# A change to a kernel

A Trainium2 kernel in Tile for eight cores. Each change is traced through the code before it is run; then its result is given, and at the end why.

## The inputs

From the reference program:

~~~python
D_MODEL = 1024
BATCH = 1
SEQ = 1024
DEPTH = 1
ATT_HEADS = 8
ATT_KV_HEADS = 2
ATT_HEAD_DIM = 64
ATT_WIDTH = ATT_HEADS * ATT_HEAD_DIM
WINDOW = 128
ATT_BLOCK = 128
N_BUCKETS = 32
MAX_DISTANCE = 128
ML_HEADS = 4
ML_DQK = 64
ML_DV = 128
ML_WIDTH = ML_HEADS * ML_DV
ML_CHUNK = 64
CONV_K = 4
D_MIX = ATT_WIDTH + ML_WIDTH
IN_SPLITS = [ATT_WIDTH, ATT_KV_HEADS * ATT_HEAD_DIM, ATT_KV_HEADS * ATT_HEAD_DIM,
             ML_HEADS * ML_DQK, ML_HEADS * ML_DQK, ML_WIDTH, ML_WIDTH, ML_HEADS, ML_HEADS]
N_IN = sum(IN_SPLITS)
SPLIT_POINTS = [int(v) for v in np.cumsum(IN_SPLITS)[:-1]]
N_GROUPS = 4
EXPERTS_PER_GROUP = 4
N_EXPERTS = N_GROUPS * EXPERTS_PER_GROUP
TOP_K = 2
D_FF_EXPERT = 512
EPS = 1e-6
kernel_name = "hymba_swa_mlstm_hier_moe"
_drawn_inputs = setup_float32
def setup_float32(seed: int = 0) -> dict:
    key = jax.random.key(0)
    ks = jax.random.split(key, 20)
    f32 = jnp.float32
    nrm = lambda k, shape, s: jax.random.normal(k, shape, f32) * s
    gate_b = jnp.concatenate([
        nrm(ks[9], (DEPTH, ML_HEADS), 0.1),
        jnp.linspace(3.0, 6.0, ML_HEADS, dtype=f32)[None, :] + nrm(ks[10], (DEPTH, ML_HEADS), 0.1)], axis=-1)
    return {
        "x": nrm(ks[0], (BATCH, SEQ, D_MODEL), 1.0),
        "rel_bias": nrm(ks[1], (N_BUCKETS, ATT_HEADS), 0.5),
        "norm_mix_g": 1.0 + nrm(ks[2], (DEPTH, D_MODEL), 0.02),
        "w_in": nrm(ks[3], (DEPTH, D_MODEL, N_IN), D_MODEL ** -0.5),
        "q_norm_g": 1.0 + nrm(ks[4], (DEPTH, ATT_HEAD_DIM), 0.02),
        "k_norm_g": 1.0 + nrm(ks[5], (DEPTH, ATT_HEAD_DIM), 0.02),
        "attn_sink": nrm(ks[6], (DEPTH, ATT_HEADS), 0.5),
        "conv_w": nrm(ks[7], (DEPTH, CONV_K, 2 * ML_HEADS * ML_DQK), CONV_K ** -0.5),
        "conv_b": nrm(ks[8], (DEPTH, 2 * ML_HEADS * ML_DQK), 0.02),
        "gate_b": gate_b,
        "mlstm_norm_g": 1.0 + nrm(ks[11], (DEPTH, ML_WIDTH), 0.02),
        "w_out": nrm(ks[12], (DEPTH, D_MIX, D_MODEL), D_MIX ** -0.5),
        "norm_ffn_g": 1.0 + nrm(ks[13], (DEPTH, D_MODEL), 0.02),
        "w_router_group": nrm(ks[14], (DEPTH, D_MODEL, N_GROUPS), D_MODEL ** -0.5),
        "b_router_group": nrm(ks[15], (DEPTH, N_GROUPS), 0.01),
        "w_router_expert": nrm(ks[16], (DEPTH, D_MODEL, N_EXPERTS), D_MODEL ** -0.5),
        "b_router_expert": nrm(ks[17], (DEPTH, N_EXPERTS), 0.01),
        "w_gate": nrm(ks[18], (DEPTH, N_EXPERTS, D_MODEL, D_FF_EXPERT), D_MODEL ** -0.5),
        "w_up": nrm(jax.random.fold_in(ks[18], 1), (DEPTH, N_EXPERTS, D_MODEL, D_FF_EXPERT), D_MODEL ** -0.5),
        "w_down": nrm(ks[19], (DEPTH, N_EXPERTS, D_FF_EXPERT, D_MODEL), D_FF_EXPERT ** -0.5),
    }
def setup_float32(seed=0):
    import zlib
    import numpy as np
    out = dict(_drawn_inputs(seed))
    spreads = {}
    factors = {'q_norm_g': 6.43,
     'k_norm_g': 6.996,
     'attn_sink': 64.0,
     'conv_b': 2.866,
     'mlstm_norm_g': 10.103,
     'b_router_group': 62.3,
     'b_router_expert': 14.593,
     'norm_ffn_g': 3.235}
    for name, (base, spread) in spreads.items():
        noise = np.random.default_rng([zlib.crc32(name.encode()), seed]).standard_normal(out[name].shape)
        drawn = base * np.exp(spread * noise) if base else spread * noise
        out[name] = __import__('jax').numpy.asarray(drawn.astype(out[name].dtype))
    for name, factor in factors.items():
        out[name] = (out[name] * factor).astype(out[name].dtype)
    return out
def setup_inputs():
    return {k: jnp.asarray(v).astype(jnp.bfloat16) for k, v in setup_float32(0).items()}
~~~

## The kernel

This version passes the check below. Parts that the changes do not touch are left out, as marked.

~~~python
import math
from contextlib import ExitStack
import ml_dtypes
import numpy as np
import concourse.bass as bass
from concourse import mybir
from concourse.replica_groups import get_cc_xor_peer_info
ACT = mybir.ActivationFunctionType
ALU = mybir.AluOpType
AX = mybir.AxisListType
BF = mybir.dt.bfloat16
F32 = mybir.dt.float32
I32 = mybir.dt.int32
U32 = mybir.dt.uint32
GROUPS = [list(range(8))]
NEG = -1.0e30
EPS = 1e-6
CAP = 256
def input_shard_spec():
    return {}
def _consts():
    p = np.arange(128)
    big = np.concatenate([np.eye(128), np.eye(128)[::-1], (p[:, None] < p[None, :]).astype(np.float64)], 1)
    small = np.zeros((4, 768), np.float32)
    for h in range(4):
        small[h, h * 128:h * 128 + 128] = -1.0
    for i in range(2):
        small[2 * i, 512 + i * 128:512 + i * 128 + 64] = 1.0
        small[2 * i + 1, 512 + i * 128 + 64:512 + i * 128 + 128] = 1.0
    return big.astype(ml_dtypes.bfloat16), small
def _bucket_onehot():
# ... lines 32 to 34 left out
    for i in range(384):
        d = int(dist[i])
        if 0 <= d < 128:
            if d < 16:
                b = d
            else:
                b = 16 + int(np.float32(np.log(np.float32(d) / np.float32(16)) / math.log(8.0)) * np.float32(16))
                b = min(b, 31)
            oh[b, i] = 1.0
    msk = np.where((dist >= 0) & (dist < 128), 0.0, NEG).astype(np.float32)
    return oh, np.broadcast_to(msk[None], (8, 384)).astype(np.float32)
def kernel(tc, ins, outs):
    nc = tc.nc
    out = outs[0]
    V, A, P, S, T = nc.vector, nc.scalar, nc.gpsimd, nc.sync, nc.tensor
# ... lines 50 to 55 left out
    for c in range(8):
        pc[c, :, :8] = (np.arange(8) < c).astype(np.float32)[None]
        pc[c, :, 8] = 1.0 if c > 0 else 0.0
        pc[c, :, 9] = 0.0 if c > 0 else NEG
    pctab = nc.inline_tensor(pc, name="pctab")
    gr_d = nc.dram_tensor("gr_d", [8, 384], BF)
    t_all = nc.dram_tensor("t_all", [1024, 1024], BF)
    zb = [nc.dram_tensor(f"zb{i}", [1024, 512], BF) for i in range(2)]
# ... lines 64 to 68 left out
    ):
        stk = ExitStack()
        sp = stk.enter_context(tc.sbuf_pool(name="ph1", bufs=1))
# ... lines 72 to 74 left out
            def __init__(self, eng):
                self.eng = eng
            def __getattr__(self, name):
                f = getattr(self.eng, name)
                if not hold[0] or not callable(f):
                    return f
                def g(*a, **k):
                    i_ = f(*a, **k)
                    if isinstance(i_, bass.BassInstruction):
                        tc.keep_in_program_order(i_)
                    return i_
                return g
        V, A, P, T = (Kept(e) for e in (nc.vector, nc.scalar, nc.gpsimd, nc.tensor))
        S = Kept(nc.sync)
        W = wp.tile([128, 8, 2312], BF, name="W")
        win = ins["w_in"][0].rearrange("(k p) n -> p k n", p=128)
        def ldw(a, b):
            return S.dma_start(out=W[:, :, a:b], in_=win[:, :, a:b])
        def after(i_, j_, sync=False):
            tc.add_manual_dep(i_.ins, j_.ins.name, mybir.DependencyInfo(mybir.DependencyClass.Sync if sync else mybir.DependencyClass.NoSync, mybir.DependencyReason.DATA), reason="order")
        hold[0] = True
        xr = gp.tile([128, 2, 1024], BF, name="xr")
        S.dma_start(out=xr[:, 1, :], in_=ins["x"][0, bass.ds(pid * 128, 128), :])
# ... lines 98 to 100 left out
        pcs = cp.tile([128, 12], F32, name="pcs")
        S.dma_start(out=pcs[:], in_=pctab[bass.ds(pid, 1), :, :].rearrange("o p f -> (o p) f"))
        ldw(1280, 1792)
        prm = cp.tile([8, 128], BF, name="prm")
        A.dma_start(out=prm[:], in_=ins["norm_mix_g"][0, :].rearrange("(k p) -> k p", p=128))
        cst = cp.tile([128, 384], BF, name="cst")
        A.dma_start(out=cst[:], in_=ctab[:, :])
        rb = cp.tile([32, 8], BF, name="rb")
        A.dma_start(out=rb[:], in_=ins["rel_bias"][:, :])
        ohs = cp.tile([32, 768], BF, name="ohs")
        A.dma_start(out=ohs[:], in_=ohtab[:, :])
        prc = cp.tile([22, 128], BF, name="prc")
        P.dma_start(out=prc[0:16, :], in_=ins["conv_w"][0].rearrange("j (m p) -> (j m) p", p=128))
        P.dma_start(out=prc[16:20, :], in_=ins["conv_b"][0, :].rearrange("(m p) -> m p", p=128))
        gbr = cp.tile([128, 8], BF, name="gbr")
# ... lines 116 to 118 left out
        mh = cp.tile([128, 12], F32, name="mh")
        gs0 = cp.tile([128, 1], F32, name="gs0")
        V.memset(mh[:], -0.5)
        A.activation(gs0[:], mh[:, 0:1], ACT.Exp)
        zero = cp.tile([128, 128], BF, name="zero")
        V.memset(zero[:], 0.0)
        ones = cp.tile([128, 128], F32, name="ones")
        V.memset(ones[:], 1.0)
        onb = cp.tile([128, 128], BF, name="onb")
        V.memset(onb[:], 1.0)
        e064 = cp.tile([128, 256], F32, name="e064")
# ... lines 130 to 132 left out
        sml = cp.tile([128, 768], F32, name="sml")
        V.memset(sml[:], 0.0)
        zt = cp.tile([128, 1024], BF, name="zt")
        V.memset(zt[:], 0.0)
        gt = sp.tile([128, 128], F32, name="gt")
        V.memset(gt[:], 0.0)
        S.dma_start(out=sml[0:4, :], in_=stab[:, :])
        vm = sp.tile([128, 4, 129], F32, name="vm")
        V.memset(vm[:, :, 128:129], 1.0)
        ux = sp.tile([128, 2, 132], F32, name="ux")
        V.memset(ux[:, :, 131:132], 0.0)
        mskT = cp.tile([128, 128], BF, name="mskT")
        P.affine_select(out=mskT[:], in_=zero[:], pattern=[[1, 128]], compare_op=ALU.is_ge, fill=NEG, base=0, channel_multiplier=-1)
        idb = cst[:, 0:128]
        flip = cst[:, 128:256]
        psn = [0]
        def ps(shape, dt=F32, tag="a", bufs=2):
            psn[0] += 1
            return pb.tile(shape, dt, name=f"ps{psn[0]}", tag=tag, bufs=bufs)
        def rsqrt_a(dst, src, scale):
            V.tensor_scalar(dst, src, scale, EPS, op0=ALU.mult, op1=ALU.add)
        def rsqrt_b(dst):
            P.tensor_tensor(dst, dst, mh[:, 0:dst.shape[1]], op=ALU.pow)
        def rsqrt(dst, src, scale):
            rsqrt_a(dst, src, scale)
            rsqrt_b(dst)
        def busy(n):
            pw = ps([128, 384], tag="s", bufs=4)
            for _ in range(n):
                T.matmul(pw[:], lhsT=idb, rhs=cst[:], start=True, stop=True)
        pp_ = ps([128, 8], BF, tag="a")
        T.transpose(pp_[:], prm[:], idb[0:8, 0:8])
        ngx = cp.tile([128, 8], F32, name="ngx")
        V.tensor_copy(ngx[:], pp_[:])
        ssx = sp.tile([128, 2], F32, name="ssx")
        rx = sp.tile([128, 2], F32, name="rx")
        junk = gp.tile([128, 1024], BF, name="junk")
        hi = sp.tile([128, 8, 256], BF, name="hi")
        lo = sp.tile([128, 8, 256], BF, name="lo")
        idft = cp.tile([128, 128], F32, name="idft")
        idf = idft[:]
        tri = cp.tile([128, 128], F32, name="tri")
        px = {}
        for b in (1, 0):
            for kk in range(2):
                px[b, kk] = ps([128, 4, 128], BF, tag="s", bufs=4)
                for k in range(4):
                    T.transpose(px[b, kk][:, k, :], xr[:, b, (kk * 4 + k) * 128:(kk * 4 + k + 1) * 128], idb)
        xg = {}
        def x_g(b, kk):
            xg[b, kk] = sp.tile([128, 4, 128], F32, name="xg", bufs=2)
            V.tensor_tensor(xg[b, kk][:], px[b, kk][:], ngx[:, kk * 4:kk * 4 + 4].unsqueeze(2).to_broadcast([128, 4, 128]), op=ALU.mult)
            A.activation(hi[:, kk * 4:kk * 4 + 4, b * 128:b * 128 + 128], xg[b, kk][:], ACT.Copy)
        def x_lo(b, kk):
            d_ = (slice(None), slice(kk * 4, kk * 4 + 4), slice(b * 128, b * 128 + 128))
            V.tensor_tensor(lo[d_], xg[b, kk][:], hi[d_], op=ALU.subtract)
# ... lines 189 to 199 left out
        grp = ps([8, 384], tag="a")
        T.matmul(grp[:], lhsT=rb[:], rhs=ohs[:, 0:384], start=True, stop=True)
        grs = cp.tile([8, 384], BF, name="grs")
        V.tensor_tensor(grs[:], grp[:], ohs[0:8, 384:768], op=ALU.add)
# ... lines 204 to 207 left out
        bias = cp.tile([128, 8, 256], BF, name="bias")
        S.dma_start(out=bias[:], in_=bass.AP(tensor=gr_d, offset=0, ap=[[1, 128], [384, 8], [1, 256]]))
        busy(4)
        def projT(pst, c0, m, toks):
            n = 0
            for k in range(8):
                for h in (hi, lo):
                    T.matmul(pst, lhsT=W[:, k, c0:c0 + m], rhs=h[:, k, toks], start=(n == 0), stop=(n == 15))
                    n += 1
        def projR(pst, c0, w, b, ks=range(8)):
            for k in ks:
                for h in (hi, lo):
                    T.matmul(pst, lhsT=h[:, k, b * 128:b * 128 + 128], rhs=W[:, k, c0:c0 + w], start=(k == 0 and h is hi), stop=(k == 7 and h is lo))
        pg = ps([128, 8], tag="b")
        projR(pg[:], 2304, 8, 1)
        busy(4)
        V.tensor_copy(idft[:], idb)
        gp8 = sp.tile([128, 8], F32, name="gp8")
        V.scalar_tensor_tensor(gp8[:], pg[:], rx[:, 1:2], gbr[:], op0=ALU.mult, op1=ALU.add)
        af = sp.tile([128, 4], F32, name="af")
        V.scalar_tensor_tensor(af[:], gp8[:, 4:8], -1.0, gp8[:, 4:8], op0=ALU.mult, op1=ALU.max)
        A.activation(af[:], af[:], ACT.Exp, scale=-1.0)
        A.activation(af[:], af[:], ACT.Ln, bias=1.0)
        A.activation(gs0[:], af[:, 0:1], ACT.Tanh)
        rsqrt(rx[:, 0:1], ssx[:, 0:1], 1.0 / 1024)
        V.tensor_tensor(tri[:], idb, cst[:, 256:384], op=ALU.add)
        pp2 = ps([128, 22], BF, tag="a")
        T.transpose(pp2[:], prc[:], idb[0:22, 0:22])
        par = cp.tile([128, 22], F32, name="par")
        V.tensor_copy(par[:], pp2[:])
        gg = cp.tile([128, 1], F32, name="gg")
        V.scalar_tensor_tensor(gg[:], par[:, 20:21], 0.125, par[:, 21:22], op0=ALU.mult, op1=ALU.mult)
        dg = sp.tile([128, 131], F32, name="dg")
        V.tensor_scalar(dg[:, 3:131], idf, rx[:, 1:2], None, op0=ALU.mult)
        V.tensor_scalar(dg[:, 0:3], idf[:, 125:128], rx[:, 0:1], pcs[:, 8:9], op0=ALU.mult, op1=ALU.mult)
        nlf = sp.tile([128, 4], F32, name="nlf")
        V.scalar_tensor_tensor(nlf[:], gp8[:, 4:8], 0.0, af[:], op0=ALU.min, op1=ALU.subtract)
        V.tensor_scalar(nlf[:], nlf[:], -1.0, None, op0=ALU.mult)
        qk = sp.tile([128, 4, 131], F32, name="qk")
        cv = sp.tile([128, 4, 128], F32, name="cv")
        en = sp.tile([128, 4, 128], F32, name="en")
        qkT = sp.tile([128, 4, 128], F32, name="qkT")
        halo = slice(125, 256)
        def conv_a(mm):
            pq = ps([128, 2, 131], tag="b")
            for m2 in range(2):
                projT(pq[:, m2, :], 768 + (mm * 2 + m2) * 128, 128, halo)
            return pq
        def conv_b(mm, pq, act):
            sl = slice(mm * 2, mm * 2 + 2)
            V.tensor_tensor(qk[:, sl, :], pq[:], rbc[:].unsqueeze(1).to_broadcast([128, 2, 131]), op=ALU.mult)
            for m in (mm * 2, mm * 2 + 1):
                if act:
                    A.activation(cv[:, m, :], qk[:, m, 0:128], ACT.Identity, scale=par[:, m:m + 1], bias=par[:, 16 + m:17 + m])
                else:
                    V.tensor_scalar(cv[:, m, :], qk[:, m, 0:128], par[:, m:m + 1], par[:, 16 + m:17 + m], op0=ALU.mult, op1=ALU.add)
        def conv_c(mm, js):
            for j in js:
                for m in (mm * 2, mm * 2 + 1):
                    wj = par[:, j * 4 + m:1 + j * 4 + m]
                    V.scalar_tensor_tensor(cv[:, m, :], qk[:, m, j:j + 128], wj, cv[:, m, :], op0=ALU.mult, op1=ALU.add)
        def conv_d(mm):
            sl = slice(mm * 2, mm * 2 + 2)
            A.activation(en[:, sl, :], cv[:, sl, :], ACT.Tanh, scale=0.5)
            V.scalar_tensor_tensor(qkT[:, sl, :], en[:, sl, :], 1.0, cv[:, sl, :], op0=ALU.add, op1=ALU.mult)
        pqk = conv_a(1)
        prb = ps([128, 131], tag="a")
        T.matmul(prb[:], lhsT=ones[:], rhs=dg[:], start=True, stop=True)
        rbc = sp.tile([128, 131], F32, name="rbc")
        V.tensor_copy(rbc[:], prb[:])
        pv = ps([128, 512], tag="b")
        projR(pv[:], 1280, 512, 1, range(0, 4))
        pnf = ps([128, 4], tag="a")
        T.matmul(pnf[:], lhsT=tri[:], rhs=nlf[:], start=True, stop=True)
        pat_ = ps([4, 132], tag="a")
        T.matmul(pat_[:, 0:128], lhsT=gp8[:, 0:4], rhs=idf, start=True, stop=False)
        T.matmul(pat_[:, 0:128], lhsT=nlf[:], rhs=tri[:], start=False, stop=True)
        T.matmul(pat_[:, 128:129], lhsT=nlf[:], rhs=ones[:, 0:1], start=True, stop=True)
        projR(pv[:], 1280, 512, 1, range(4, 8))
        apT = sp.tile([4, 132], F32, name="apT")
        nF = sp.tile([128, 4], F32, name="nF")
        ap_ = sp.tile([128, 4], F32, name="ap_")
        agr = sp.tile([4, 2], F32, name="agr")
        mloc = sp.tile([128, 4], F32, name="mloc")
        wsx = sp.tile([128, 4], F32, name="wsx")
# ... lines 293 to 297 left out
        A.activation(en[:, 2:4, :], cv[:, 2:4, :], ACT.Tanh, scale=0.5)
        V.tensor_tensor_scan(gt[0:4, :], ones[0:4, :], apT[:, 0:128], NEG, op0=ALU.mult, op1=ALU.max)
        V.tensor_copy(nF[:], pnf[:])
        V.scalar_tensor_tensor(qkT[:, 2:4, :], en[:, 2:4, :], 1.0, cv[:, 2:4, :], op0=ALU.add, op1=ALU.mult)
# ... lines 302 to 306 left out
        qkr = sp.tile([128, 12, 64], F32, name="qkr")
        vhi = sp.tile([128, 2, 128], BF, name="vhi")
        vlo = sp.tile([128, 2, 128], BF, name="vlo")
        def kv_out(b, pkv):
            A.activation(qkr[:, 8 + 2 * b:10 + 2 * b, :], pkv[:, 0:128].rearrange("p (h d) -> p h d", h=2), ACT.Copy, scale=rx[:, b:b + 1])
            A.activation(vhi[:, b, :], pkv[:, 128:256], ACT.Copy, scale=rx[:, b:b + 1])
            V.scalar_tensor_tensor(vlo[:, b, :], pkv[:, 128:256], rx[:, b:b + 1], vhi[:, b, :], op0=ALU.mult, op1=ALU.subtract)
        pgt = ps([128, 64], tag="a")
        T.matmul(pgt[:], lhsT=gt[:], rhs=idf[:, 0:64], start=True, stop=True)
        pk = ps([128, 2, 128], tag="a")
        for i in range(2):
# ... lines 318 to 322 left out
        kw = sp.tile([128, 4, 64], F32, name="kw")
# ... lines 324 to 326 left out
        for i in range(2):
            for h2 in range(2):
                h = 2 * i + h2
                T.matmul(pu[h2 * 64:h2 * 64 + 64, i, 0:129], lhsT=kw[:, h, :], rhs=vm[:, h, :], start=True, stop=True)
        pa = ps([128, 2, 2], tag="a")
        for i in range(2):
            T.matmul(pa[:, i, :], lhsT=sml[0:4, 512 + i * 128:640 + i * 128], rhs=agr[:], start=True, stop=True)
        u_i = A.activation(ux[:, :, 0:129], pu[:, :, 0:129], ACT.Copy)
        V.tensor_copy(ux[:, :, 129:131], pa[:])
        projR(pkv1[:], 512, 256, 1, range(4, 8))
        uall = sp.tile([128, 8, 264], F32, name="uall")
        with tc.collective(replica_groups=GROUPS, shared_outs=[uall[:]], sems=1) as cc:
            (rs,) = cc.sems
            inc = cc.remote_dma_broadcast_einops(uall[:], ux[:].rearrange("p a b -> p (a b)"), remote_sem=rs, repeat="R p f -> S p R f")
            cc.wait_inc(rs, inc, acquire=[uall[:]])
        kv_out(1, pkv1)
        pkv0 = ps([128, 256], tag="b")
        projR(pkv0[:], 512, 256, 0)
        kv_out(0, pkv0)
        mg = cp.tile([128, 512], BF, name="mg")
        S.dma_start(out=mg[:], in_=ins["mlstm_norm_g"][0:1, :].to_broadcast([128, 512]))
        after(ldw(1792, 2304), u_i, True)
        WO = wp.tile([128, 8, 1024], BF, name="WO")
        wo = ins["w_out"][0].rearrange("(k p) n -> p k n", p=128)
        S.dma_start(out=WO[:, 4:8, :], in_=wo[:, 4:8, :])
        sink = cp.tile([128, 8], BF, name="sink")
        S.dma_start(out=sink[:], in_=ins["attn_sink"][0:1, :].to_broadcast([128, 8]))
        S.dma_start(out=WO[:, 0:4, :], in_=wo[:, 0:4, :])
        fg = cp.tile([128, 1024], BF, name="fg")
        S.dma_start(out=fg[:], in_=ins["norm_ffn_g"][0:1, :].to_broadcast([128, 1024]))
        rbias = cp.tile([128, 20], BF, name="rbias")
        S.dma_start(out=rbias[:, 0:4], in_=ins["b_router_group"][0:1, :].to_broadcast([128, 4]))
        S.dma_start(out=rbias[:, 4:20], in_=ins["b_router_expert"][0:1, :].to_broadcast([128, 16]))
        wr = cp.tile([128, 8, 20], BF, name="wr")
        S.dma_start(out=wr[:, :, 0:4], in_=ins["w_router_group"][0].rearrange("(k p) n -> p k n", p=128))
        last = [None, S.dma_start(out=wr[:, :, 4:20], in_=ins["w_router_expert"][0].rearrange("(k p) n -> p k n", p=128))]
        def paced(**kw):
            i_ = S.dma_start(**kw)
            if last[-2] is not None:
                after(i_, last[-2], True)
            last.append(i_)
        WG, WU, WD = [], [], []
        for e in range(2):
            g = wp.tile([128, 8, 512], BF, name=f"wg{e}")
            u = wp.tile([128, 8, 512], BF, name=f"wu{e}")
            d = wp.tile([128, 4, 1024], BF, name=f"wd{e}")
            for t_, n_ in ((g, "w_gate"), (u, "w_up"), (d, "w_down")):
                src = ins[n_][0, bass.ds(pid + 8 * e, 1), :, :].rearrange("o (k p) n -> p (o k) n", p=128)
                kn = t_.shape[1] // 2
                for hf in range(2):
                    paced(out=t_[:, hf * kn:hf * kn + kn, :], in_=src[:, hf * kn:hf * kn + kn, :])
            WG.append(g), WU.append(u), WD.append(d)
        for zz in zb:
            for a in range(4):
                paced(out=zz[a * 256:a * 256 + 256, :].rearrange("(p a) d -> p (a d)", a=2), in_=zt[:])
        sq = sp.tile([128, 12, 64], F32, name="sq")
        ssq = sp.tile([128, 12], F32, name="ssq")
        qT = sp.tile([128, 4, 128], F32, name="qT")
        kT = sp.tile([128, 256], F32, name="kT")
        def norm_a(hs):
            V.reduce_sum(ssq[:, hs], sq[:, hs, :], axis=AX.X)
            rsqrt(ssq[:, hs], ssq[:, hs], 1.0 / 64)
        def norm_b(hs):
            V.tensor_tensor(qkr[:, hs, :], qkr[:, hs, :], ssq[:, hs].unsqueeze(2).to_broadcast([128, 4, 64]), op=ALU.mult)
# ... lines 391 to 405 left out
        gm = sp.tile([128, 2, 8], F32, name="gm")
        V.tensor_tensor(gm[:], ua[:, :, :, 130], pcs[:, 0:8].unsqueeze(1).to_broadcast([128, 2, 8]), op=ALU.mult)
        pf = sp.tile([128, 2, 8], F32, name="pf")
        for i in range(2):
            V.tensor_tensor_scan(pf[:, i, :], ones[:, 0:8], gm[:, i, :], 0.0, op0=ALU.mult, op1=ALU.add)
        tot = sp.tile([128, 2], F32, name="tot")
        V.tensor_copy(tot[:], pf[:, :, 7])
        val = sp.tile([128, 2, 8], F32, name="val")
        nmsk = sp.tile([128, 8], F32, name="nmsk")
# ... lines 415 to 419 left out
        mi = sp.tile([128, 2], F32, name="mi")
        V.reduce_max(mi[:], val[:], axis=AX.X)
        V.tensor_tensor(mi[:], mi[:], tot[:], op=ALU.max)
        V.tensor_tensor(val[:], val[:], mi[:].unsqueeze(2).to_broadcast([128, 2, 8]), op=ALU.subtract)
        v_i = A.activation(val[:], val[:], ACT.Exp)
# ... lines 425 to 427 left out
        for h in range(4):
            sl = slice(h * 128, h * 128 + 128)
            T.matmul(pd[:, sl], lhsT=sml[:, sl], rhs=gt[:], start=True, stop=False)
            T.matmul(pd[:, sl], lhsT=idb, rhs=mskT[:], start=False, stop=True)
        DT = sp.tile([128, 512], F32, name="DT")
        pmi = ps([128, 4], tag="a")
        T.matmul(pmi[:, 0:2], lhsT=e064[:, 0:128], rhs=mi[:], start=True, stop=True)
        T.matmul(pmi[:, 2:4], lhsT=e064[:, 128:256], rhs=mi[:], start=True, stop=True)
        for h in range(4):
            sl = slice(h * 128, h * 128 + 128)
# ... lines 438 to 440 left out
        ci = sp.tile([128, 2, 129], F32, name="ci")
        cw = sp.tile([128, 4, 129], F32, name="cw")
# ... lines 443 to 445 left out
        def cin_(i, s):
            if s == (4 if i else 0):
                V.tensor_scalar(ci[:, i, :], ua[:, i, s, 0:129], val[:, i, s:s + 1], None, op0=ALU.mult)
            else:
                V.scalar_tensor_tensor(ci[:, i, :], ua[:, i, s, 0:129], val[:, i, s:s + 1], ci[:, i, :], op0=ALU.mult, op1=ALU.add)
        P.tensor_scalar(mg[:], mg[:], 0.5, None, op0=ALU.mult)
        for i, s in ((0, 0), (1, 4), (0, 1), (1, 5), (0, 2), (1, 6), (0, 3)):
            cin_(i, s)
        mfl = sp.tile([128, 4], F32, name="mfl")
        V.tensor_tensor(mfl[:].rearrange("p (i two) -> p two i", two=2), pmi[:].rearrange("p (two i) -> p two i", two=2), nF[:].rearrange("p (i two) -> p two i", two=2), op=ALU.subtract)
        mr = sp.tile([128, 4], F32, name="mr")
        V.tensor_tensor(mr[:], mfl[:], mloc[:], op=ALU.max)
        ex = sp.tile([128, 12], F32, name="ex")
        V.tensor_tensor(ex[:, 0:4], mfl[:], mr[:], op=ALU.subtract)
        V.tensor_tensor(ex[:, 4:8], mloc[:], mr[:], op=ALU.subtract)
        V.tensor_scalar(ex[:, 8:12], mr[:], -1.0, None, op0=ALU.mult)
        A.activation(ex[:], ex[:], ACT.Exp)
        conv_b(0, pqq, True)
        norm_b(qs_[0])
        conv_c(0, (1,))
# ... lines 466 to 473 left out
        mix = gp.tile([128, 1024], F32, name="mix")
        ptq = []
        for j2 in range(2):
            ptq.append(ps([128, 2, 128], tag="a"))
            for j in range(2):
                T.transpose(ptq[j2][:, j, :], qkr[:, 4 * j2 + 2 * j:4 * j2 + 2 * j + 2, :].rearrange("p h d -> p (h d)"), idf)
            A.activation(qT[:, 2 * j2:2 * j2 + 2, :], ptq[j2][:], ACT.Copy, scale=gg[:])
        hrx = sp.tile([128, 1], F32, name="hrx")
        V.tensor_scalar(hrx[:], rx[:, 1:2], 0.5, None, op0=ALU.mult)
        og = sp.tile([128, 512], F32, name="og")
        A.activation(og[:], po[:], ACT.Tanh, scale=hrx[:])
        psc = []
        mx = sp.tile([128, 8], F32, name="mx")
        nm = sp.tile([128, 8], F32, name="nm")
        es = sp.tile([128, 8], F32, name="es")
        sm = sp.tile([128, 8], F32, name="sm")
        Pm = sp.tile([128, 8, 256], BF, name="Pm")
        PT = sp.tile([128, 16, 128], BF, name="PT")
        def softmax_a(bk):
            hs = slice(2 * bk, 2 * bk + 2)
            V.reduce_max(mx[:, hs], psc[bk][:], axis=AX.X)
            V.tensor_tensor(mx[:, hs], mx[:, hs], sink[:, hs], op=ALU.max)
            V.tensor_scalar(nm[:, hs], mx[:, hs], -1.0, None, op0=ALU.mult)
        def softmax_b(bk):
            for h in (2 * bk, 2 * bk + 1):
                A.activation(Pm[:, h, :], psc[bk][:, h % 2, :], ACT.Exp, bias=nm[:, h:h + 1], accum_out=sm[:, h:h + 1])
        def score(bk):
            psc.append(ps([128, 2, 256], tag="s", bufs=4))
            T.matmul(psc[bk][:], lhsT=flip, rhs=bias[:, 2 * bk:2 * bk + 2, :], start=True, stop=False)
            for h2 in range(2):
                h = 2 * bk + h2
                q0, j = (h // 4) * 64, h % 4
                T.matmul(psc[bk][:, h2, :], lhsT=qT[q0:q0 + 64, j, :], rhs=kT[q0:q0 + 64, :], start=False, stop=(h2 == 1))
# ... lines 507 to 509 left out
        for h in range(4):
            i, q0 = h // 2, (h % 2) * 64
            dst = pst if q0 == 0 else pst2
            T.matmul(dst[:, i * 128:i * 128 + 128], lhsT=qkT[q0:q0 + 64, 2 + i, :], rhs=qkT[q0:q0 + 64, i, :], start=True, stop=True)
        SD = sp.tile([128, 4, 128], F32, name="SD")
        for par_, src in ((0, pst), (1, pst2)):
# ... lines 516 to 519 left out
        ini = sp.tile([128, 4, 129], F32, name="ini")
        for i in range(2):
            pi_ = ps([128, 2, 129], tag="a")
            for h2 in range(2):
                h = 2 * i + h2
                T.matmul(pi_[:, h2, :], lhsT=SD[:, h, :], rhs=vm[:, h, :], start=True, stop=True)
            for h2 in range(2):
                h = 2 * i + h2
                A.activation(ini[:, h, :], pi_[:, h2, :], ACT.Copy, scale=ex[:, 4 + h:5 + h])
        nu = sp.tile([128, 4, 129], F32, name="nu")
        ssh = sp.tile([128, 4], F32, name="ssh")
        score(2)
        for h in range(4):
            i, q0 = h // 2, (h % 2) * 64
            pin = ps([128, 129], tag="b")
            T.matmul(pin[:], lhsT=qkT[q0:q0 + 64, i, :], rhs=ci[q0:q0 + 64, i, :], start=True, stop=True)
            V.scalar_tensor_tensor(nu[:, h, :], pin[:], ex[:, h:h + 1], ini[:, h, :], op0=ALU.mult, op1=ALU.add)
            A.activation(junk[:, 0:128], nu[:, h, 0:128], ACT.Square, accum_out=ssh[:, h:h + 1])
        softmax_a(1)
        score(3)
        den = sp.tile([128, 4], F32, name="den")
        V.scalar_tensor_tensor(den[:], nu[:, :, 128], -1.0, nu[:, :, 128], op0=ALU.mult, op1=ALU.max)
        V.tensor_tensor(den[:], den[:], ex[:, 8:12], op=ALU.max)
        V.scalar_tensor_tensor(den[:], den[:], EPS, den[:], op0=ALU.mult, op1=ALU.mult)
        V.scalar_tensor_tensor(den[:], ssh[:], 1.0 / 128, den[:], op0=ALU.mult, op1=ALU.add)
# ... lines 545 to 551 left out
        def split(src, c0, n, h_, l_, hT, lT):
# ... lines 553 to 555 left out
            for a, aT, E in ((h_, hT, A), (l_, lT, V)):
                pt = ps([128, n, 128], BF, tag="a" if a is h_ else "b")
                for k in range(n):
                    T.transpose(pt[:, k, :], a[:, c0 + k * 128:c0 + k * 128 + 128], idb)
                dst = aT[:, c0 // 128:c0 // 128 + n, :]
                if E is A:
                    A.activation(dst, pt[:], ACT.Copy)
                else:
                    V.tensor_copy(dst, pt[:])
        def split_half(src, half, h_, l_, hT, lT):
            split(src, half * 512, 4, h_, l_, hT, lT)
        mxh = gp.tile([128, 1024], BF, name="mxh")
        mxl = gp.tile([128, 1024], BF, name="mxl")
        mhT, mlT = W[:, :, 2048:2176], W[:, :, 2176:2304]
        def w_out(kh, nhs=(0, 1), parts=(0, 1)):
            for i_ in parts:
                m_ = (mhT, mlT)[i_]
                for nh in nhs:
                    for k in range(kh * 4, kh * 4 + 4):
                        T.matmul(px1[nh][:], lhsT=m_[:, k, :], rhs=WO[:, k, nh * 512:nh * 512 + 512], start=(k == 4 and i_ == 0), stop=(k == 3 and i_ == 1))
        split_half(mix, 1, mxh, mxl, mhT, mlT)
        softmax_a(3)
        softmax_b(3)
        V.tensor_tensor(es[:], sink[:], mx[:], op=ALU.subtract)
        A.activation(es[:], es[:], ACT.Exp)
        px1 = [ps([128, 512], tag="s", bufs=4) for _ in range(2)]
        w_out(1, (0, 1), (0,))
        V.tensor_tensor(sm[:], sm[:], es[:], op=ALU.add)
        V.reciprocal(sm[:], sm[:])
        for h4 in range(4):
            ptp = ps([128, 4, 128], BF, tag="a")
            for h2 in range(2):
                for b in range(2):
                    T.transpose(ptp[:, h2 * 2 + b, :], Pm[:, h4 * 2 + h2, b * 128:b * 128 + 128], idb)
            if h4 % 2:
                A.activation(PT[:, h4 * 4:h4 * 4 + 4, :], ptp[:], ACT.Copy)
            else:
                V.tensor_copy(PT[:, h4 * 4:h4 * 4 + 4, :], ptp[:])
        pat = ps([128, 8, 64], tag="a")
        for h in range(8):
            kv = (h // 4) * 64
            n = 0
            for b in range(2):
                for vv in (vhi, vlo):
                    T.matmul(pat[:, h, :], lhsT=PT[:, h * 2 + b, :], rhs=vv[:, b, kv:kv + 64], start=(n == 0), stop=(n == 3))
                    n += 1
        V.tensor_tensor(mix[:, 0:512].rearrange("p (h d) -> p h d", h=8), pat[:], sm[:].unsqueeze(2).to_broadcast([128, 8, 64]), op=ALU.mult)
        w_out(1, (0, 1), (1,))
        split_half(mix, 0, mxh, mxl, mhT, mlT)
        w_out(0, (0,))
        w_out(0, (1,))
        hold[0] = False
        stk.close()
        stk = ExitStack()
        sp = stk.enter_context(tc.sbuf_pool(name="ph2", bufs=1, reuse_waits="tile"))
        kp = stk.enter_context(tc.sbuf_pool(name="wrk", bufs=2, reuse_waits="tile"))
        x1 = gp.tile([128, 1024], F32, name="x1")
        tt = sp.tile([128, 1024], F32, name="tt")
        th = sp.tile([128, 1024], BF, name="th")
        tl = sp.tile([128, 1024], BF, name="tl")
        thT = sp.tile([128, 8, 128], BF, name="thT")
        tlT = sp.tile([128, 8, 128], BF, name="tlT")
        ssp = sp.tile([128, 2], F32, name="ssp")
        for nh in range(2):
            sl = slice(nh * 512, nh * 512 + 512)
            V.tensor_tensor(x1[:, sl], px1[nh][:], xr[:, 1, sl], op=ALU.add)
            V.tensor_tensor(tt[:, sl], x1[:, sl], fg[:, sl], op=ALU.mult)
            split_half(tt, nh, th, tl, thT, tlT)
        for nh in range(2):
            sl = slice(nh * 512, nh * 512 + 512)
            A.activation(junk[:, sl], x1[:, sl], ACT.Square, accum_out=ssp[:, nh:nh + 1])
        ss2 = sp.tile([128, 1], F32, name="ss2")
        V.tensor_tensor(ss2[:], ssp[:, 0:1], ssp[:, 1:2], op=ALU.add)
        rsqrt(ss2[:], ss2[:], 1.0 / 1024)
        plg = ps([128, 20], tag="a")
        n = 0
        for k in range(8):
            for m_ in (thT, tlT):
                T.matmul(plg[:], lhsT=m_[:, k, :], rhs=wr[:, k, :], start=(n == 0), stop=(n == 15))
                n += 1
        lg = sp.tile([128, 20], F32, name="lg")
        V.scalar_tensor_tensor(lg[:], plg[:], ss2[:], rbias[:], op0=ALU.mult, op1=ALU.add)
        gmx = sp.tile([128, 1], F32, name="gmx")
        V.reduce_max(gmx[:], lg[:, 0:4], axis=AX.X)
        ngm = sp.tile([128, 1], F32, name="ngm")
        V.tensor_scalar(ngm[:], gmx[:], -1.0, None, op0=ALU.mult)
        ge = sp.tile([128, 4], F32, name="ge")
        gs = sp.tile([128, 1], F32, name="gs")
        A.activation(ge[:], lg[:, 0:4], ACT.Exp, bias=ngm[:], accum_out=gs[:])
        goh = sp.tile([128, 4], F32, name="goh")
        V.tensor_scalar(goh[:], lg[:, 0:4], gmx[:], None, op0=ALU.is_ge)
        V.tensor_scalar(goh[:], goh[:], -1.0, -NEG, op0=ALU.add, op1=ALU.mult)
        em = sp.tile([128, 4, 4], F32, name="em")
        V.tensor_tensor(em[:], lg[:, 4:20].rearrange("p (g e) -> p g e", g=4), goh[:].unsqueeze(2).to_broadcast([128, 4, 4]), op=ALU.add)
        top = sp.tile([128, 8], F32, name="top")
        emf = em[:].rearrange("p g e -> p (g e)")
        V.max(top[:], emf)
        w12 = sp.tile([128, 2], F32, name="w12")
        dl = sp.tile([128, 1], F32, name="dl")
        V.tensor_tensor(dl[:], top[:, 1:2], top[:, 0:1], op=ALU.subtract)
        A.activation(dl[:], dl[:], ACT.Exp)
        V.scalar_tensor_tensor(w12[:, 0:1], dl[:], 1.0, gs[:], op0=ALU.add, op1=ALU.mult)
        V.reciprocal(w12[:, 0:1], w12[:, 0:1])
        V.tensor_tensor(w12[:, 1:2], w12[:, 0:1], dl[:], op=ALU.mult)
        comb = sp.tile([128, 16], F32, name="comb")
        c2 = sp.tile([128, 16], F32, name="c2")
        V.tensor_scalar(comb[:], emf, top[:, 0:1], w12[:, 0:1], op0=ALU.is_equal, op1=ALU.mult)
        V.tensor_scalar(c2[:], emf, top[:, 1:2], w12[:, 1:2], op0=ALU.is_equal, op1=ALU.mult)
        V.tensor_tensor(comb[:], comb[:], c2[:], op=ALU.add)
        mk = sp.tile([128, 16], BF, name="mk")
        V.tensor_scalar(mk[:], comb[:], 0.0, None, op0=ALU.is_gt)
        pps = ps([128, 32], tag="a")
        T.matmul(pps[:, 0:16], lhsT=cst[:, 256:384], rhs=mk[:], start=True, stop=True)
        T.matmul(pps[:, 16:32], lhsT=onb[:], rhs=mk[:], start=True, stop=True)
        snd = sp.tile([128, 6, 16], BF, name="snd")
        V.tensor_copy(snd[:, 2, :], comb[:])
        V.tensor_tensor(snd[:, 3, :], comb[:], snd[:, 2, :], op=ALU.subtract)
        V.tensor_copy(snd[:, 4, :], ss2[:].to_broadcast([128, 16]))
        V.tensor_tensor(snd[:, 5, :], ss2[:].to_broadcast([128, 16]), snd[:, 4, :], op=ALU.subtract)
        V.tensor_copy(snd[:, 1, :], pps[:, 16:32])
        lp = sp.tile([128, 16], F32, name="lp")
        V.scalar_tensor_tensor(lp[:], mk[:], -8192.0, pps[:, 0:16], op0=ALU.mult, op1=ALU.add)
        V.scalar_tensor_tensor(snd[:, 0, :], lp[:], 8192.0, snd[:, 1, :], op0=ALU.add, op1=ALU.subtract)
        call = sp.tile([128, 8, 96], BF, name="call")
        yall = [W[:, :, 0:512], W[:, :, 512:1024]]
        fall = [W[:, :, 1024:1536], W[:, :, 1536:2048]]
        ccs = ExitStack()
        cc = ccs.enter_context(tc.collective(replica_groups=GROUPS, shared_outs=[t_all[:, :], call[:], *yall, *fall], sems=6))
        i0 = cc.remote_dma_broadcast_einops(t_all[:, :], th[:], remote_sem=cc.sems[0], repeat="R p f -> S (R p) f")
        i1 = cc.remote_dma_broadcast_einops(call[:], snd[:].rearrange("p v e -> p (v e)"), remote_sem=cc.sems[1], repeat="R p f -> S p R f")
        cc.wait_inc(cc.sems[1], i1, acquire=[call[:]])
        cc.wait_inc(cc.sems[0], i0, acquire=[t_all[:, :]])
        A.activation(junk[0:1, 0:1], dl[0:1, :], ACT.Silu)
        my = sp.tile([128, 9, 16], F32, name="my")
        P.iota(my[:, 6, :].rearrange("p (e s) -> p e s", e=2), [[0, 2], [0, 8]], base=0, channel_multiplier=1, allow_small_or_imprecise_dtypes=True)
        P.iota(my[:, 7, :].rearrange("p (e s) -> p e s", e=2), [[0, 2], [1, 8]], base=0, channel_multiplier=0, allow_small_or_imprecise_dtypes=True)
        V.memset(my[:, 8, :], 1.0)
        io = sp.tile([128, 128], BF, name="io")
        P.iota(io[:], [[1, 128]], base=0, channel_multiplier=0, allow_small_or_imprecise_dtypes=True)
        padc = sp.tile([128, 1], F32, name="padc")
        P.iota(padc[:], [[1, 1]], base=1024, channel_multiplier=1, allow_small_or_imprecise_dtypes=True)
        pidv = V.partition_id()
        cv_ = call[:].rearrange("p s (ve c) -> p s ve c", c=8)[:, :, :, bass.ds(pidv, 1)].rearrange("p s ve o -> p s (ve o)")
        V.tensor_copy(my[:, 0:6, :].rearrange("p v (e s) -> p s (v e)", e=2), cv_)
        inc = sp.tile([128, 2, 8], F32, name="inc")
        for e in range(2):
            V.tensor_tensor_scan(inc[:, e, :], ones[:, 0:8], my[:, 1, e * 8:e * 8 + 8], 0.0, op0=ALU.mult, op1=ALU.add)
        pos = sp.tile([128, 16], F32, name="pos")
        V.tensor_tensor(pos[:], my[:, 0, :], inc[:].rearrange("p e s -> p (e s)"), op=ALU.add)
        def slots(j0, t_="m"):
            if j0:
                pj = kp.tile([128, 16], F32, name="pj" + t_, bufs=1)
                V.tensor_scalar(pj[:], pos[:], -128.0 * j0, None, op0=ALU.add)
            else:
                pj = pos
            g = kp.tile([128, 16], F32, name="g" + t_, bufs=1)
            V.tensor_scalar(g[:], pj[:], 128.0, None, op0=ALU.is_ge)
            pm = kp.tile([128, 16], F32, name="pm" + t_, bufs=1)
            V.scalar_tensor_tensor(pm[:], g[:], -128.0, pj[:], op0=ALU.mult, op1=ALU.add)
            ohm = kp.tile([128, 16, 128], BF, name="ohm", bufs=1)
            vals = kp.tile([128, 2, 7, 16], BF, name="vals", bufs=1)
            sidx = kp.tile([128, 2, 2], I32, name="sidx" + t_, bufs=1)
            gidx = kp.tile([128, 2, 2], I32, name="gidx" + t_, bufs=1)
            wsl = kp.tile([128, 2, 2], F32, name="wsl" + t_, bufs=1)
            rsl = kp.tile([128, 2, 2], F32, name="rsl" + t_, bufs=1)
            for e in range(2):
                es_ = slice(e * 8, e * 8 + 8)
                for q in range(e * 8, e * 8 + 8):
                    (P if q > 12 else V).tensor_scalar(ohm[:, q, :], io[:], pm[:, q:q + 1], None, op0=ALU.is_equal)
                if e == 0:
                    V.tensor_tensor(vals[:, 1, :, :], my[:, 2:9, :], g[:].unsqueeze(1).to_broadcast([128, 7, 16]), op=ALU.mult)
                    V.tensor_tensor(vals[:, 0, :, :], my[:, 2:9, :], vals[:, 1, :, :], op=ALU.subtract)
            for e in range(2):
                psl = ps([128, 2, 7], tag="a")
                for s_ in range(8):
                    T.matmul(psl[:], lhsT=ohm[:, e * 8 + s_, :], rhs=vals[:, :, :, e * 8 + s_], start=(s_ == 0), stop=(s_ == 7))
                sl_ = kp.tile([128, 2, 7], F32, name="sl_" + t_, bufs=1)
                V.tensor_copy(sl_[:], psl[:])
                V.scalar_tensor_tensor(gidx[:, e, :], sl_[:, :, 5], 128.0, sl_[:, :, 4], op0=ALU.mult, op1=ALU.add)
                V.tensor_tensor(rsl[:, e, :], sl_[:, :, 2], sl_[:, :, 3], op=ALU.add)
                V.tensor_tensor(wsl[:, e, :], sl_[:, :, 0], sl_[:, :, 1], op=ALU.add)
                fi = kp.tile([128, 2], F32, name="fi" + t_, bufs=1)
                V.scalar_tensor_tensor(fi[:], sl_[:, :, 5], 128.0, sl_[:, :, 4], op0=ALU.mult, op1=ALU.add)
                em1 = kp.tile([128, 2], F32, name="em1" + t_, bufs=1)
                V.tensor_scalar(em1[:], sl_[:, :, 6], -1.0, padc[:], op0=ALU.add, op1=ALU.mult)
                V.tensor_tensor(sidx[:, e, :], fi[:], em1[:], op=ALU.subtract)
            return gidx, sidx, wsl, rsl
        def gather(ix, t_="m", es_=(0, 1)):
            tgs = []
            for e in es_:
                for jj in range(2):
                    tg = kp.tile([128, 1024], BF, name="tg" + t_, bufs=4 if t_ == "m" else 2)
                    P.indirect_dma_start(out=tg[:], out_offset=None, in_=t_all[:, :], in_offset=bass.IndirectOffsetOnAxis(ap=ix[0][:, e, jj:jj + 1].bitcast(U32), axis=0))
                    tgs.append(tg)
            return tgs
        def up(e, tgs, ix, t_="m"):
            tT = kp.tile([128, 8, 256], BF, name="tT")
            for jj in range(2):
                tn = kp.tile([128, 1024], BF, name="tn")
                V.tensor_scalar(tn[:], tgs[(e * 2 if len(tgs) == 4 else 0) + jj][:], ix[3][:, e, jj:jj + 1], None, op0=ALU.mult)
                for kk in range(2):
                    pt = ps([128, 4, 128], BF, tag="a")
                    for k in range(4):
                        c0 = (kk * 4 + k) * 128
                        T.transpose(pt[:, k, :], tn[:, c0:c0 + 128], idb)
                    dst = tT[:, kk * 4:kk * 4 + 4, jj * 128:jj * 128 + 128]
                    if kk == 0:
                        A.activation(dst, pt[:], ACT.Copy)
                    else:
                        V.tensor_copy(dst, pt[:])
            hh = kp.tile([128, 4, 256], BF, name="hh" + t_, bufs=2 if t_ == "m" else 1)
            for f in range(4):
                pg = ps([128, 512], tag="s", bufs=4)
                for q, w in ((0, WG[e]), (1, WU[e])):
                    for k in range(8):
                        T.matmul(pg[:, q * 256:q * 256 + 256], lhsT=w[:, k, f * 128:f * 128 + 128], rhs=tT[:, k, :], start=(k == 0), stop=(k == 7))
                sg = kp.tile([128, 256], F32, name="sg")
                A.activation(sg[:], pg[:, 0:256], ACT.Silu)
                V.tensor_tensor(hh[:, f, :], sg[:], pg[:, 256:512], op=ALU.mult)
            return hh
        def down(nh, e, jj, hh, ix):
            py = ps([128, 512], tag="s", bufs=4)
            for f in range(4):
                T.matmul(py[:], lhsT=hh[:, f, jj * 128:jj * 128 + 128], rhs=WD[e][:, f, nh * 512:nh * 512 + 512], start=(f == 0), stop=(f == 3))
            yt = kp.tile([128, 512], BF, name="yt", bufs=4)
            if jj == 0:
                A.activation(yt[:], py[:], ACT.Copy, scale=ix[2][:, e, jj:jj + 1])
            else:
                V.tensor_scalar(yt[:], py[:], ix[2][:, e, jj:jj + 1], None, op0=ALU.mult)
            i_ = P.indirect_dma_start(
                out=zb[nh][:, :], out_offset=bass.IndirectOffsetOnAxis(ap=ix[1][:, e, jj:jj + 1].bitcast(U32), axis=0),
                in_=yt[:], in_offset=None, oob_is_err=False)
            tc.declare_no_dep(i_.ins, group=f"z{nh}", reason="rows apart")
            tc.add_to_no_dep_group(f"z{nh}", i_.ins)
        ix = slots(0)
        tgs = gather(ix)
        cmx = sp.tile([1, 1], F32, name="cmx")
        V.tensor_tensor(cmx[:], inc[0:1, 0, 7:8], inc[0:1, 1, 7:8], op=ALU.max)
        cmi = sp.tile([1, 1], I32, name="cmi")
        V.tensor_copy(cmi[:], cmx[:])
        def warm(n):
            pw = ps([128, 512], tag="s", bufs=4)
            for _ in range(n):
                T.matmul(pw[:], lhsT=idb, rhs=WD[0][:, 0, 0:512], start=True, stop=True)
        nmax = nc.values_load(cmi[0:1, 0:1], min_val=0, max_val=1024)
        with tc.If(nmax > 256):
            for j0 in (2, 4, 6):
                ix2 = slots(j0, "f")
                for e in range(2):
                    tg2 = gather(ix2, "f", (e,))
                    h2 = up(e, tg2, ix2, "f")
                    for nh in range(2):
                        for jj in range(2):
                            down(nh, e, jj, h2, ix2)
        warm(8)
        hhs = [up(e, tgs, ix) for e in range(2)]
        def send(nh):
            return cc.remote_dma_broadcast_einops(yall[nh], zb[nh][:, :], remote_sem=cc.sems[2 + nh], rearrange="R (S t) d -> S t R d")
        incs = []
        for nh in range(2):
            for e in range(2):
                for jj in range(2):
                    down(nh, e, jj, hhs[e], ix)
                if nh == 1 and e == 0:
                    incs.append(send(0))
        incs.append(send(1))
        for nh in range(2):
            cc.wait_inc(cc.sems[2 + nh], incs[nh], acquire=[yall[nh]])
        warm(8)
        fins = []
        for nh in range(2):
            sl = slice(nh * 512, nh * 512 + 512)
            fin = sp.tile([128, 512], BF, name=f"fin{nh}")
            pf_ = ps([128, 512], tag="s", bufs=4)
            for r in range(8):
                T.matmul(pf_[:], lhsT=idb, rhs=yall[nh][:, r, :], start=(r == 0), stop=(r == 7))
            V.tensor_tensor(fin[:], pf_[:], x1[:, sl], op=ALU.add)
            fins.append(fin)
            if nh == 0:
                warm(10)
        for arm in tc.SwitchCoreId([mybir.EngineType.Pool]):
            r = arm.logical % 8
            for nh in range(2):
                if r:
                    peer = get_cc_xor_peer_info(arm.logical, r, node_id_4=int(arm) // 128)
                    cc.remote_dma(fall[nh][:, r, :], fins[nh][:], remote_sem=cc.sems[4 + nh], pid=peer.peer_pid, routing_id=peer.peer_routing_id, dma_engine_mask=peer.peer_dma_mask)
                else:
                    n_in = sum(bin(get_cc_xor_peer_info(arm.logical + q, q, node_id_4=int(arm) // 128).peer_dma_mask).count("1") for q in range(1, 8))
                    cc.wait_inc(cc.sems[4 + nh], n_in, acquire=[fall[nh]])
        ccs.close()
        for nh in range(2):
            sl = slice(nh * 512, nh * 512 + 512)
            S.dma_start(out=out[0, 0:128, sl], in_=fins[nh][:])
            S.dma_start(out=out[0, 128:1024, :].rearrange("(r p) d -> p r d", p=128)[:, :, sl], in_=fall[nh][:, 1:8, :])
        stk.close()
~~~

## The check

Each version is built for the chip and then run in the instruction-level simulator with its race detector on. The run must end, and the outputs must be finite and agree with the reference within bounds. A version can fail by a data race, a semaphore race, a deadlock, NaN or inf, wrong values, a read of memory that it has not written, or a refusal by the build. The simulator fills memory that was never written with NaN and refuses most reads of bytes that still belong to an earlier tile. Tile gives a tile its slot at its first write; tiles of one tag take their slots in the order in which the code first writes them, while other ready work may be reordered; a deadlock over slots is found when the kernel is built.

## Change 1, to the kernel above

~~~diff
--- before.py
+++ after.py
@@ -768,7 +768,12 @@
                 pg = ps([128, 512], tag="s", bufs=4)
                 for q, w in ((0, WG[e]), (1, WU[e])):
                     for k in range(8):
-                        T.matmul(pg[:, q * 256:q * 256 + 256], lhsT=w[:, k, f * 128:f * 128 + 128], rhs=tT[:, k, :], start=(k == 0), stop=(k == 7))
+                        o_, r_ = pg[:, q * 256:q * 256 + 256], tT[:, k, :]
+                        if t_ == "m":
+                            o_, r_ = (a_.shape_from_register(wide[e][0]) for a_ in (o_, r_))
+                        m_ = T.matmul(o_, lhsT=w[:, k, f * 128:f * 128 + 128], rhs=r_, start=(k == 0), stop=(k == 7))
+                        if t_ == "m":
+                            after(m_, wide[e][1])
                 sg = kp.tile([128, 256], F32, name="sg")
                 A.activation(sg[:], pg[:, 0:256], ACT.Silu)
                 V.tensor_tensor(hh[:, f, :], sg[:], pg[:, 256:512], op=ALU.mult)
@@ -789,14 +794,20 @@
             tc.add_to_no_dep_group(f"z{nh}", i_.ins)
         ix = slots(0)
         tgs = gather(ix)
-        cmx = sp.tile([1, 1], F32, name="cmx")
-        V.tensor_tensor(cmx[:], inc[0:1, 0, 7:8], inc[0:1, 1, 7:8], op=ALU.max)
-        cmi = sp.tile([1, 1], I32, name="cmi")
+        cmx = sp.tile([1, 3], F32, name="cmx")
+        V.tensor_tensor(cmx[:, 0:1], inc[0:1, 0, 7:8], inc[0:1, 1, 7:8], op=ALU.max)
+        V.tensor_scalar(cmx[:, 1:3], inc[0:1, :, 7], 128.0, 256.0, op0=ALU.max, op1=ALU.min)
+        cmi = sp.tile([1, 3], I32, name="cmi")
         V.tensor_copy(cmi[:], cmx[:])
         def warm(n):
             pw = ps([128, 512], tag="s", bufs=4)
             for _ in range(n):
                 T.matmul(pw[:], lhsT=idb, rhs=WD[0][:, 0, 0:512], start=True, stop=True)
+        wide = []
+        for e in range(2):
+            reg = nc.tensor.shape_register(e)
+            ncol = nc.tensor.value_load(cmi[0:1, 1 + e:2 + e], min_val=128, max_val=256)
+            wide.append((reg, nc.tensor.move_shape([reg], [[(1, ncol)]])))
         nmax = nc.values_load(cmi[0:1, 0:1], min_val=0, max_val=1024)
         with tc.If(nmax > 256):
             for j0 in (2, 4, 6):
~~~

### Trace

1. The hunks in order.
   - Hunk 1, in `up`: the output `pg[:, q * 256:q * 256 + 256]` (PSUM, tag "s", 4 slots) and the moving operand `tT[:, k, :]` (SBUF bf16) take their column count from shape register `wide[e][0]` when `t_ == "m"`. Each such matmul gets a NoSync edge to `wide[e][1]`.
   - Hunk 2: `cmx` and `cmi` grow from `[1, 1]` to `[1, 3]`. Columns 1:3 hold the two expert counts clamped to 128..256.
   - Hunk 2, later: TensorE loads each clamped count and moves it into shape register `e`, before the `tc.If`.

2. Who writes the counts? `snd[:, 1, :]` copies `pps[:, 16:32]`, the ones-matrix product with `mk`. Every partition therefore holds one core's count per expert, at most 128, which bf16 holds exactly. `my[:, 0:6, :]` takes these from `call` after `cc.wait_inc(cc.sems[1], i1, ...)`. `inc[:, e, :]` scans eight sources, so `inc[0:1, e, 7]` is the total for local expert e. `inc[0:1, :, 7]` has shape [1, 2], matching `cmx[:, 1:3]`. `op0=ALU.max` with 128 and then `op1=ALU.min` with 256 gives a total of 90 as 128, 140 as 140 and 300 as 256. Column 0 still receives its own maximum. All three columns are written before `V.tensor_copy(cmi[:], cmx[:])`, so the register loads have defined bytes.

3. Do the loads agree with the indices? `cmi[0:1, 1 + e:2 + e]` is column 1 for e=0 and column 2 for e=1, with bounds 128 and 256 matching the clamp. Column 0 remains the source of `nmax`. The scalar growth is 8 bytes per tile, so space is not at issue.

4. Could a matmul use the register before it is set? `after(i_, j_)` adds a dependency of its first argument on its second, as in `after(ldw(1792, 2304), u_i, True)`. Here the matmul is tied to the `move_shape` of the same e. Both are on TensorE, and two separate registers serve the two experts, so e=1 does not overwrite e=0's width. `up(..., "f")` inside the `If` takes the old fixed operands, and `wide` is filled before `up` is first called. This suspicion closes. The exact lowering of the shape-register calls is not covered by the Trainium skill.

5. Do the matmul shapes agree? Both output and moving operand get the same `ncol`. For `ncol`=140 and q=0 the output is columns 0..139; for q=1 it is 256..395. The stationary operand stays 128 by 128. Each group's eight trips, k=0, k=4 and k=7, name the same columns, with `start` only at k=0. The q=1 start follows completion of q=0 accumulation. The Trainium skill's PSUM page says a first matmul clears bits over the whole bank, not the data; the finished q=0 sums therefore remain.

6. Do the omitted columns contain needed tokens? `pos` ranks the chosen tokens compactly over the sources, so valid slots run from 0 to count-1. The gathered and transposed `tT` is filled for all 256 columns. Slots beyond the count have zero weight and zero occupancy, so `em1` becomes `-padc`, and `sidx` becomes at least 1024, outside the 1024 rows of `zb`. With `oob_is_err=False` the scatter drops them. In `down` each hh column is a separate output row, so an unwanted column does not mix into a valid token. Wrong final values do not follow from the smaller width by itself.

7. Who writes the columns that the following instructions read? The consumers are unchanged: `A.activation(sg[:], pg[:, 0:256], ACT.Silu)` and `V.tensor_tensor(hh[:, f, :], sg[:], pg[:, 256:512], op=ALU.mult)`. With `ncol`=140 the activation reads 0..255, while this tile wrote 0..139. Columns 140..255 and 396..511 have no writer under this `pg`. There is no memset between allocation and these reads.

8. Could the width be 256 everywhere, closing that gap? Across the eight cores there are 1024 tokens with two choices each, 2048 assignments over sixteen experts, average 128. If every expert held 256, the total would be 4096. At least eight experts must therefore have fewer than 256, barring equality ties that select extra experts, so some core takes a partial width. At width 128 exactly half of each pair of column ranges is unwritten.

9. What do those bytes hold? `pg` is [128, 512] fp32, 2048 bytes per partition, one whole bank in a ring of four. `warm(8)` allocates a `pw` of the same tag and writes all 512 columns; px1 and the earlier phase-one tiles also use that tag. For f=0..3, and again for e=1, each new `pg` takes a released slot. Its first write covers 0..`ncol`-1; the tail still carries an earlier owner's data, such as a `pw`, `px1` or previous `pg`. The data may be finite and later discarded, but the check refuses a read of bytes belonging to an earlier tile before the scatter can discard anything.

10. Do semaphores or a bank conflict arise earlier? The matmul, activation and vector accesses remain on one `pg` tile with tracked dependencies; no collective increment or wait changes. The slot order through f=0, a middle f=2 and f=3 is unchanged. No new cycle appears.

11. Ranking: the partial write followed by full-width reads occurs on some core on every schedule because the counts force it. It is met in the first narrow `up`, at the Silu or, for the second half, the product. The design is numerically benign for stale finite data, but not for tile ownership. The forecast is a refused stale read; the remaining uncertainty is whether a register-shaped write is accounted at its runtime or declared width.

Verdict before the run: it reads memory that it has not written, or goes out of bounds (chance of passing: 23 in 100).

### Result

The version read memory that it had not written, or went out of bounds.

~~~text
concourse.bass_interp.WorkerFailure: Worker process crashed during simulation: 1 (exit code 1), 2 (exit code 1), 3 (exit code 1), 4 (exit code 1), 5 (exit code 1), 6 (exit code 1), 7 (exit code 1), 8 (exit code 1)
Worker 1 raised RuntimeError: Attempt to read data for psum tensor ps144_2321 (id: 144) accessed memory that's potentially conflicting with
- ps45_762 (line 151, id: 45)
(The other workers' errors are in this exception's `raised`, and on stderr.)
~~~

## Trying a fix

Steps 7 and 9 found this. The tile read is ps144_2321 (id 144), likely a main-path `pg`; the old owner is ps45_762 (id 45), created at line 151, the `pb.tile` return. Every byte needs a writer under the new tile before Silu and the product read it.

~~~diff
--- before.py
+++ after.py
@@ -767,4 +767,6 @@
             for f in range(4):
                 pg = ps([128, 512], tag="s", bufs=4)
+                if t_ == "m":
+                    V.memset(pg[:], 0.0)
                 for q, w in ((0, WG[e]), (1, WU[e])):
                     for k in range(8):
~~~

The memset gives all 512 fp32 columns a writer under the new `pg`; `start=(k == 0)` still overwrites the used columns, and the tails yield zero in `hh`. No space is added. The memset becomes the tile's first write, so VectorE waits for a released slot, but each of four slots is released by earlier reads, so no cycle is expected. The main risk is a fault of the register-shaped matmuls hidden behind the first read. Chance of passing: 77 in 100.

The patched version passed the check.

The run confirms that a memset of the whole `pg` cures the fault for the check; the patched version was not run on a chip. The register-shaped matmuls stay. Given up: on the main path each tile's first matmul waits for VectorE. Columns 128:256 and 384:512 alone would suffice, since `ncol` is at least 128. "each of four slots is released by earlier reads" is false: `pw` has no reader, and its matmuls are its last use.

## Why change 1 failed

The check refuses most reads of bytes that still belong to an earlier tile, those of the Silu and the product here included, even where the values are discarded later. A new `pg` owns only what is written under it, and taking a slot of tag "s" writes nothing. Before the change each half's matmuls named all 256 columns, so the two full-width readers met no older bytes.

On a chip the tail slots lie past the count, and `padc` puts their `sidx` at 1024 or more, outside `zb`.

On a chip. Only the checker objects to this; by the code and the pages no harm to the result on a chip follows (not run).

The trace in hindsight. The forecast was right, and steps 7 to 9 decided it. Step 8's count holds: eight experts at 256 would use all 2048 choices, so at least eight of sixteen fall below 256. Step 11's doubt, whether a register-shaped write is "accounted at its runtime or declared width", is answered by the refusal: the runtime width. Step 4's question of how the register calls are lowered is met by the patched version, which keeps those calls and passes the check.

To carry over. When a matmul's column count moves into a shape register, check every later reader of that PSUM tile at the smallest count. Columns it no longer writes need another writer under the same tile, or the readers must leave them out, even if their results are discarded.
